# A change to a kernel

A Trainium2 kernel in Tile for eight cores. Each change is traced through the code before it is run; then its result is given, and at the end why.

## The inputs

From the reference program:

~~~python
D_MODEL = 1024
BATCH = 1
SEQ = 512
DEPTH = 1
HG_HEADS = 4
HG_KDIM = 128
HG_VDIM = 128
HG_WIDTH = HG_HEADS * HG_KDIM
HG_CHUNK = 64
ATT_GROUPS = ((128, 1), (512, 4), (2048, 16))
ATT_HEADS_PER_GROUP = 4
ATT_HEAD_DIM = 128
N_ATT_HEADS = ATT_HEADS_PER_GROUP * len(ATT_GROUPS)
ATT_QKV_WIDTH = N_ATT_HEADS * ATT_HEAD_DIM
ATT_WIDTH = ATT_HEADS_PER_GROUP * ATT_HEAD_DIM
ATT_BLOCK = 128
ALIBI_MAX = 8.0
COL_WIDTHS = (HG_WIDTH, HG_WIDTH, HG_HEADS * HG_VDIM, HG_HEADS * HG_VDIM,
              ATT_QKV_WIDTH, ATT_QKV_WIDTH, ATT_QKV_WIDTH, D_MODEL, D_MODEL)
IN_COLS = sum(COL_WIDTHS)
D_FF = 2816
CONV_W = 3
N_MOD = 6
EPS = 1e-6
kernel_name = "hybrid_hgrn2_dilated_attn_convffn_adaln"
_drawn_inputs = setup_float32
def setup_float32(seed: int = 0) -> dict:
    key = jax.random.key(0)
    ks = jax.random.split(key, 18)
    nrm = jax.random.normal
    f32 = jnp.float32
    D = D_MODEL
    return {
        "x": nrm(ks[0], (BATCH, SEQ, D), f32),
        "c": nrm(ks[1], (BATCH, D), f32),
        "w_ada": nrm(ks[2], (DEPTH, D, N_MOD * D), f32) * (0.5 * D ** -0.5),
        "b_ada": nrm(ks[3], (DEPTH, N_MOD * D), f32) * 0.01,
        "g_norm_mix": 1.0 + 0.02 * nrm(ks[4], (DEPTH, D), f32),
        "w_in": nrm(ks[5], (DEPTH, D, IN_COLS), f32) * D ** -0.5,
        "lb_logits": 0.1 * nrm(ks[6], (DEPTH + 1, HG_WIDTH), f32),
        "g_hg_norm": 1.0 + 0.02 * nrm(ks[7], (DEPTH, HG_HEADS, HG_VDIM), f32),
        "w_branch_a": nrm(ks[8], (DEPTH, HG_HEADS * HG_VDIM, D), f32) * (HG_HEADS * HG_VDIM) ** -0.5,
        "w_branch_b": nrm(ks[9], (DEPTH, ATT_WIDTH, D), f32) * ATT_WIDTH ** -0.5,
        "w_out": nrm(ks[10], (DEPTH, D, D), f32) * D ** -0.5,
        "g_norm_ffn": 1.0 + 0.02 * nrm(ks[11], (DEPTH, D), f32),
        "w_up": nrm(ks[12], (DEPTH, D, 2 * D_FF), f32) * D ** -0.5,
        "conv_w": nrm(ks[13], (DEPTH, CONV_W, D_FF), f32) * CONV_W ** -0.5,
        "conv_b": 0.01 * nrm(ks[14], (DEPTH, D_FF), f32),
        "w_down": nrm(ks[15], (DEPTH, D_FF, D), f32) * D_FF ** -0.5,
        "g_final": 1.0 + 0.02 * nrm(ks[16], (D,), f32),
    }
def setup_float32(seed=0):
    import zlib
    import numpy as np
    out = dict(_drawn_inputs(seed))
    spreads = {}
    factors = {'b_ada': 3.143,
     'g_norm_mix': 4.412,
     'lb_logits': 8.0,
     'g_hg_norm': 7.074,
     'g_norm_ffn': 13.767,
     'conv_b': 39.059,
     'g_final': 8.287}
    for name, (base, spread) in spreads.items():
        noise = np.random.default_rng([zlib.crc32(name.encode()), seed]).standard_normal(out[name].shape)
        drawn = base * np.exp(spread * noise) if base else spread * noise
        out[name] = __import__('jax').numpy.asarray(drawn.astype(out[name].dtype))
    for name, factor in factors.items():
        out[name] = (out[name] * factor).astype(out[name].dtype)
    return out
def setup_inputs():
    return {k: jnp.asarray(v).astype(jnp.bfloat16) for k, v in setup_float32(0).items()}
~~~

## The kernel

This version passes the check below. Parts that the changes do not touch are left out, as marked.

~~~python
import contextlib
import numpy as np
import ml_dtypes
from concourse.libnrt import PhysicalAddress, get_dma_mask_from_physical, logical_to_physical_core_id
from concourse import mybir
import concourse.bass as bass
BF = mybir.dt.bfloat16
F32 = mybir.dt.float32
AF = mybir.ActivationFunctionType
OP = mybir.AluOpType
ENG = mybir.EngineType
G8 = [list(range(8))]
EPS = 1e-6
NEG = -1e30
def input_shard_spec():
    e = ("core_a", "core_b", "hbm")
    return {"conv_w": (None, None, e), "conv_b": (None, e)}
def hgrn_consts():
    t = np.arange(128)
    T = np.zeros((8, 128, 128), np.float32)
    T[0] = (t[:, None] <= t[None, :])
    for li, n in enumerate((64, 32, 16, 8, 4)):
# ... lines 23 to 37 left out
    M = np.zeros((3, 128, 128), np.float32)
    s, q = t[:, None], t[None, :]
    M[0] = (s // 16 == q // 16) & (s % 16 < 8) & (q % 16 >= 8)
    M[1] = (s // 8 == q // 8) & (s % 8 < 4) & (q % 8 >= 4)
    M[2] = (s // 4 == q // 4) & (s <= q)
    ident = np.eye(128, dtype=np.float32)
    allc = np.concatenate([T, M], 0).transpose(1, 0, 2).reshape(128, 11 * 128)
    return np.concatenate([ident, -ident, allc], 1).astype(ml_dtypes.bfloat16)
def attn_bias():
    out = np.zeros((4, 128, 8, 128), np.float32)
# ... lines 48 to 60 left out
def arm_tables():
    out = np.zeros((8, 128, 2048), ml_dtypes.bfloat16)
    h = hgrn_consts()[:, 256:]
    bias = attn_bias()
    for r in range(8):
        if r % 2 == 0:
            out[r, :, 0:11 * 128] = h
        else:
            out[r] = np.ascontiguousarray(bias[r // 2]).view(ml_dtypes.bfloat16)
    return out.reshape(1024, 2048)
MAN = {ENG.SP, ENG.PE, ENG.Activation, ENG.DVE}
def kernel(tc, ins, outs):
    es = contextlib.ExitStack()
    with es:
        es.enter_context(tc.manual_schedule(engines=MAN))
        body(tc, ins, outs, es)
def body(tc, ins, outs, es):
    nc = tc.nc
    V, A, P, T, S = nc.vector, nc.scalar, nc.gpsimd, nc.tensor, nc.sync
# ... lines 80 to 83 left out
    def after(inst, target):
        t = getattr(target, "ins", target)
        tc.add_manual_dep(inst.ins, t.name, sync_dep)
    w_in = ins["w_in"][0].rearrange("(k p) c -> p k c", p=128)
    w_ada = ins["w_ada"][0].rearrange("(k p) c -> p k c", p=128)
    pool = es.enter_context(tc.sbuf_pool(name="main", bufs=1))
    mid_es = contextlib.ExitStack()
    mid = mid_es.enter_context(tc.sbuf_pool(name="mid", bufs=1))
    def tl(shape, dt, name):
        return pool.tile(shape, dt, name=name)
    def ml(shape, dt, name):
        return mid.tile(shape, dt, name=name)
    def rows(name):
        h = ins[name]
        ap = h[:] if len(h.shape) == 1 else h[:, :].flatten() if len(h.shape) == 2 else h[:, :, :].flatten()
        return ap.rearrange("(a b) -> a b", b=128)
    pk1 = tl([76, 128], BF, "pk1")
    S.dma_start(out=pk1[0:8, :], in_=rows("c"))
    idn = tl([128, 256], BF, "idn")
    A.dma_start(out=idn[:], in_=idn_d[:, :])
    ident, nident = idn[:, 0:128], idn[:, 128:256]
    xf = [ml([128, 1024], BF, f"xf{i}") for i in range(4)]
    for i in range(3):
        A.dma_start(out=xf[i][:], in_=ins["x"][0][i * 128:(i + 1) * 128, :])
    ones = tl([128, 128], BF, "ones")
    V.memset(ones[:], 1.0)
# ... lines 110 to 115 left out
    LNEXP = "natural_log_exp_and_others"
    A.preload_act_table_set("sigmoid_and_others")
    pid = nc.partition_id()
    odd = nc.snap(pid % 2)
    pj = pid // 2
    wada1 = ml([128, 8, 256], BF, "wada1")
    S.dma_start(out=wada1[:], in_=w_ada[:, :, bass.ds(pid * 256, 256)])
    S.dma_start(out=xf[3][:], in_=ins["x"][0][384:512, :])
    S.dma_start(out=pk1[8:16, :], in_=rows("g_norm_mix"))
    S.dma_start(out=pk1[16:64, :], in_=rows("b_ada"))
    S.dma_start(out=pk1[64:72, :], in_=rows("lb_logits"))
    S.dma_start(out=pk1[72:76, :], in_=rows("g_hg_norm"))
# ... lines 128 to 134 left out
    identf = tl([128, 128], F32, "identf")
    P.tensor_copy(identf[:], ident)
    pairf = tl([128, 128], BF, "pairf")
    for h in range(2):
        P.tensor_tensor(out=pairf[:, 64 * h:64 * h + 64], in0=ident[:, 0:64], in1=ident[:, 64:128], op=OP.add)
    onesf = tl([128, 64], F32, "onesf")
    P.memset(onesf[:], 1.0)
# ... lines 142 to 148 left out
    def lnexp(out, src, n):
        A.activation(out, src, AF.Ln, bias=epsb[0:out.shape[0], :], scale=1.0 / n)
        A.activation(out, out, AF.Exp, scale=-0.5)
    def warm(ps, n):
        for _ in range(n):
            T.matmul(ps[:], lhsT=ones[:], rhs=wrm[:], start=True, stop=True)
    pj_es = contextlib.ExitStack()
    qj = pj_es.enter_context(tc.psum_pool(name="pjps", bufs=1))
    pjt = [qj.tile([128, 512], F32, name=f"pj{i}") for i in range(2)]
    pjn = [0]
    def pj_tile():
        pjn[0] += 1
        return pjt[(pjn[0] - 1) % 2]
    with tc.sbuf_pool(name="ph0", bufs=1) as p0, tc.psum_pool(name="ps0", bufs=1) as q0:
        junk = q0.tile([128, 512], F32, name="junk")
        sm0 = q0.tile([128, 512], F32, name="sm0")
# ... lines 165 to 167 left out
        tpx = [q0.tile([128, 2, 512], BF, name=f"tpx{k}") for k in range(4)]
        warm(junk, 8)
        sgc = p0.tile([8, 128], F32, name="sgc")
        A.activation(sgc[:], pk1[0:8, :], AF.Sigmoid)
        cs = p0.tile([8, 128], BF, name="cs")
        V.tensor_tensor(out=cs[:], in0=pk1[0:8, :], in1=sgc[:], op=OP.mult)
        T.transpose(tpc, cs[:], ident[0:8, 0:8])
        warm(junk, 4)
        m1 = p0.tile([128, 2], F32, name="m1")
        ssa = p0.tile([128, 8], F32, name="ssa")
        rrt = p0.tile([128, 4], F32, name="rrt")
        m1c = None
        def stats(i):
            sq = p0.tile([128, 1024], BF, name=f"sq{i}")
            A.activation(sq[:, 0:576], xf[i][:, 0:576], AF.Square, accum_out=ssa[:, 2 * i:2 * i + 1])
            V.tensor_tensor_reduce(out=sq[:, 576:1024], in0=xf[i][:, 576:1024], in1=xf[i][:, 576:1024], scale=1.0,
                                   scalar=1024 * EPS, op0=OP.mult, op1=OP.add, accum_out=ssa[:, 2 * i + 1:2 * i + 2])
        def rstd(i):
            V.tensor_tensor(out=rrt[:, i:i + 1], in0=ssa[:, 2 * i:2 * i + 1], in1=ssa[:, 2 * i + 1:2 * i + 2], op=OP.add)
            return P.tensor_tensor(out=rrt[:, i:i + 1], in0=rrt[:, i:i + 1], in1=mh[:, 0:1], op=OP.pow)
        def norm(i):
            xn = p0.tile([128, 1024], BF, name=f"xn{i}")
            V.tensor_scalar(out=xn[:], in0=xf[i][:], scalar1=rrt[:, i:i + 1], scalar2=32.0, op0=OP.mult, op1=OP.mult)
            for k in range(8):
                T.transpose(tpx[k // 2][:, k % 2, i * 128:(i + 1) * 128], xn[:, k * 128:(k + 1) * 128], ident)
        stats(0)
        V.tensor_copy(scb[:], tpc)
# ... lines 195 to 202 left out
        norm(1)
        m1c = A.copy(m1[:], mps)
        stats(2)
        stats(3)
        rstd(2)
        lastpow = rstd(3)
        warm(junk, 4)
        T.transpose(tp1, pk1[:], ident[0:76, 0:76])
        V.tensor_copy(v1[:], tp1)
        norm(2)
        norm(3)
        with tc.collective(replica_groups=G8, shared_outs=[m1all[:]], sems=1, stream="m") as cc:
            (r,) = cc.sems
            inc = cc.remote_dma_broadcast_einops(m1all[:], m1[:], remote_sem=r, repeat="R p f -> S p R f")
            m1t = cc.last_trigger
            cc.wait_inc(r, inc, acquire=[m1all[:]])
        after(P.memset(fo, 0.0), lastpow)
        segs = []
        ev = (512, 0, 1024, 1536, 6656, 7168, 7680, 8192, 8192)
        od = [2048 + (3 * ti + g) * 512 for ti, g in ((0, 0), (1, 0), (0, 1), (1, 1), (0, 2), (1, 2), (2, 0), (2, 1), (2, 2))]
        armt = ml([128, 2048], BF, "armt")
        for i in range(9):
            w = ml([128, 8, 128], BF, f"seg{i}")
            off = pj * 128 + odd * (od[i] - ev[i]) + ev[i]
            if i == 8:
                pass
            elif i == 1:
                S.dma_start(out=w[:, 0:4], in_=w_in[:, 0:4, bass.ds(off, 128)])
                after(S.dma_start(out=w[:, 4:8], in_=w_in[:, 4:8, bass.ds(off, 128)]), m1c)
            else:
                S.dma_start(out=w[:], in_=w_in[:, :, bass.ds(off, 128)])
            segs.append(w)
            if i == 2:
                S.dma_start(out=armt[:], in_=arm_d[bass.ds(pid * 128, 128), :])
        mv = m1all[:].rearrange("p r i -> p (r i)")
        V.tensor_tensor(out=Bm[:], in0=mv[:, 0:8], in1=v1[:, 16:24], op=OP.add)
        V.tensor_tensor(out=Am[:], in0=mv[:, 8:16], in1=v1[:, 24:32], op=OP.add)
        V.scalar_tensor_tensor(out=Am[:], in0=Am[:], scalar=1.0, in1=v1[:, 8:16], op0=OP.add, op1=OP.mult)
        for k in range(8):
            if k in (2, 3, 6):
                A.activation(hT[:, k, :], tpx[k // 2][:, k % 2, :], AF.Identity, bias=Bm[:, k:k + 1], scale=Am[:, k:k + 1])
            else:
                V.tensor_scalar(out=hT[:, k, :], in0=tpx[k // 2][:, k % 2, :], scalar1=Am[:, k:k + 1],
                                scalar2=Bm[:, k:k + 1], op0=OP.mult, op1=OP.add)
    pj01 = []
    for w in segs[0:2]:
        ps = pj_tile()
        order = (0, 1, 2, 4, 3, 5, 6, 7)
        for k in order:
            T.matmul(ps[:], lhsT=w[:, k, :], rhs=hT[:, k, :], start=(k == 0), stop=(k == 7))
        pj01.append(ps)
    def pdma(**kw):
        after(P.dma_start(**kw), m1t)
    xs = tl([64, 1024], BF, "xs")
    pdma(out=xs[:], in_=ins["x"][0][bass.ds(pid * 64, 64), :])
    pdma(out=pk2[0:8, :], in_=rows("g_norm_ffn"))
    gfin = tl([128, 512], BF, "gfin")
    for h in range(2):
        pdma(out=gfin[64 * h:64 * h + 64, :], in_=ins["g_final"][h * 512:(h + 1) * 512].partition_broadcast(64))
    cwd, cbd = ins["conv_w"][0], ins["conv_b"]
    pdma(out=pk2[16:22, :], in_=cwd[:, 0:256].rearrange("t (i c) -> t i c", c=128))
    pdma(out=pk2[22:25, 0:96], in_=cwd[:, 256:352])
    pdma(out=pk2[25:27, :], in_=cbd[:, 0:256].rearrange("t (i c) -> (t i) c", c=128))
    pdma(out=pk2[27:28, 0:96], in_=cbd[:, 256:352])
    wada2 = tl([128, 8, 512], BF, "wada2")
    wab = tl([128, 8, 1024], BF, "wab")
    wout = tl([128, 8, 1024], BF, "wout")
    wup = tl([128, 8, 736], BF, "wup")
    wo_d = ins["w_out"][0].rearrange("(k p) c -> p k c", p=128)
    wu_d = ins["w_up"][0].rearrange("(k p) c -> p k c", p=128)
    def bulk(arm):
        if arm == "a":
            S.dma_start(out=segs[8][:], in_=w_in[:, :, bass.ds(pj * 128 + od[8], 128)])
        S.dma_start(out=wada2[:], in_=w_ada[:, :, bass.ds(pid * 512 + 2048, 512)])
        S.dma_start(out=wab[:, 0:4, :], in_=ins["w_branch_a"][0].rearrange("(h p) c -> p h c", p=128))
        S.dma_start(out=wab[:, 4:8, :], in_=ins["w_branch_b"][0].rearrange("(h p) c -> p h c", p=128))
        S.dma_start(out=wout[:, :, 0:512], in_=wo_d[:, :, 0:512])
        S.dma_start(out=wout[:, :, 512:768], in_=wo_d[:, :, 512:768])
        if arm == "h":
            S.dma_start(out=wout[:, :, 768:1024], in_=wo_d[:, :, 768:1024])
            S.dma_start(out=wup[:, 0:3, 0:352], in_=wu_d[:, 0:3, bass.ds(pid * 352, 352)])
        else:
            S.dma_start(out=wout[:, 0:4, 768:1024], in_=wo_d[:, 0:4, 768:1024])
    m2 = tl([128, 4], F32, "m2")
    def mod2(q, tag, bufs=1):
        ps = q.tile([128, 4], F32, name="mps2", tag=tag, bufs=bufs)
        for i in range(4):
            for k in range(8):
                T.matmul(ps[:, i:i + 1], lhsT=wada2[:, k, i * 128:(i + 1) * 128], rhs=scb[:, k:k + 1],
                         start=(k == 0), stop=(k == 7))
        A.copy(m2[:], ps[:])
    yr = tl([128, 8, 64], BF, "yr")
    grs = [tl([128, 8, 128], BF, f"gr{n}") for n in range(2)]
    m2all = tl([128, 8, 4], F32, "m2all")
    x2 = tl([128, 8, 64], BF, "x2")
    x2a = tl([128, 8, 64], F32, "x2a")
    x2n = tl([128, 8, 64], BF, "x2n")
    v2 = tl([128, 28], F32, "v2")
    xT = tl([128, 8, 64], BF, "xT")
    g1p = tl([128, 8], F32, "g1p")
    g2p = tl([128, 8], F32, "g2p")
    A2 = tl([128, 8], F32, "A2")
    B2 = tl([128, 8], F32, "B2")
    g2s = tl([128, 512], F32, "g2s")
    tiles = [(0, 128), (128, 128), (256, 128), (384, 128), (512, 128), (640, 64)]
    wds = (128, 128, 96)
    hk = (0, 1, 2, 4, 6, 8)
    h2 = [tl([128, 8, hk[h + 1] - hk[h], 64], BF, f"h2{h}") for h in range(5)]
    hd = [h.rearrange("p r k t -> p r (k t)") for h in h2]
    hkt = [(h, k - hk[h]) for h in range(5) for k in range(hk[h], hk[h + 1])]
    hts = []
    def phase2(cc, arm, ybi):
        sy, sm = cc.sems[0], cc.sems[2]
        hts.clear()
        trig = {}
        def send_y():
            inc = cc.remote_dma_broadcast_einops(yr[:], yb[:], remote_sem=sy, rearrange="R p S f -> S p R f")
            trig["y"] = cc.last_trigger
            cc.wait_inc(sy, inc, acquire=[yr[:]])
        def send_g(n):
            sg = cc.sems[1 if n == 0 else 10]
            w = 128 if arm == "h" else 4
            inc = cc.remote_dma_broadcast_einops(grs[n][:, :, 0:w], gss[n][:].rearrange("p s c t -> p s (c t)")[:, :, 0:w],
                                                 remote_sem=sg, rearrange="R p S f -> S p R f")
            cc.wait_inc(sg, inc, acquire=[grs[n][:]])
        def send_m():
            inc = cc.remote_dma_broadcast_einops(m2all[:], m2[:], remote_sem=sm, repeat="R p f -> S p R f")
            trig["m"] = cc.last_trigger
            cc.wait_inc(sm, inc, acquire=[m2all[:]])
        if arm == "a":
            send_g(0)
            send_g(1)
            send_y()
            send_m()
        else:
            send_g(0)
            send_m()
            send_y()
            send_g(1)
        yt_, m2t = trig["y"], trig["m" if arm == "a" else "y"]
        if arm == "h":
            after(S.dma_start(out=wup[:, 3:6, 0:352], in_=wu_d[:, 3:6, bass.ds(pid * 352, 352)]), ybi)
            after(S.dma_start(out=wup[:, 6:8, 0:352], in_=wu_d[:, 6:8, bass.ds(pid * 352, 352)]), m2t)
        else:
            after(S.dma_start(out=wout[:, 4:8, 768:1024], in_=wo_d[:, 4:8, 768:1024]), ybi)
            S.dma_start(out=wup[:, :, 0:352], in_=wu_d[:, :, bass.ds(pid * 352, 352)])
        S.dma_start(out=wup[:, :, 384:736], in_=wu_d[:, :, bass.ds(pid * 352 + 2816, 352)])
        with tc.sbuf_pool(name=f"ph2{arm}", bufs=1, reuse_waits="tile") as p2, tc.psum_pool(name=f"ps2{arm}", bufs=1, reuse_waits="tile") as q2:
            phase2_body(p2, q2, cc)
    mg = tl([128, 8, 64], BF, "mg")
    t1 = tl([128, 8, 64], BF, "t1")
    t2 = tl([128, 8, 64], BF, "t2")
    g2t = tl([8, 128], F32, "g2t")
    brs = [tl([128, 4, 64], BF, f"brs{i}") for i in range(2)]
    sq2 = tl([128, 8, 64], BF, "sq2")
    ri = tl([128, 64], F32, "ri")
    def phase2_body(p2, q2, cc):
        tpb_ = q2.tile([128, 1024], BF, name="tpb")
        oT = [pjt[i][:, 0:256].rearrange("p (a b) -> p a b", a=4) for i in range(2)]
        g2b = q2.tile([128, 512], F32, name="g2b")
        bra = [g2b[:, 0:256].rearrange("p (a t) -> p a t", a=4), q2.tile([128, 4, 64], F32, name="bra1")]
        brb = [q2.tile([128, 4, 64], F32, name=f"brb{i}") for i in range(2)]
        msc = q2.tile([128, 512], F32, name="msc")
        tpb = tpb_
        junk = tpb[:].bitcast(F32)
        tp2 = tpb[:, 0:28]
        tpr = tpb[:, 512:1024].rearrange("p (k t) -> p k t", k=8)
        T.transpose(tp2, pk2[:], ident[0:28, 0:28])
        for k in range(8):
            T.transpose(tpr[:, k, :], xs[:, k * 128:(k + 1) * 128], ident[0:64, 0:64])
        A.copy(xT[:], tpr)
        A.copy(v2[:], tp2)
        warm(msc[:], 4)
        for pos in range(8):
            ct = (pos % 2) * 4 + pos // 2
            for h in range(4):
                T.matmul(bra[pos // 4][:, pos % 4, :], lhsT=wab[:, h, ct * 128:(ct + 1) * 128], rhs=yr[:, 2 * h, :],
                         start=(h == 0), stop=(h == 3))
            for h in range(4):
                T.matmul(brb[pos // 4][:, pos % 4, :], lhsT=wab[:, 4 + h, ct * 128:(ct + 1) * 128], rhs=yr[:, 2 * h + 1, :],
                         start=(h == 0), stop=(h == 3))
        m2v = m2all[:].rearrange("p r i -> p (r i)")
        V.tensor_tensor(out=g1p[:], in0=m2v[:, 0:8], in1=v1[:, 32:40], op=OP.add)
        V.tensor_scalar(out=g1p[:], in0=g1p[:], scalar1=1.0, scalar2=None, op0=OP.add)
        V.tensor_tensor(out=B2[:], in0=m2v[:, 8:16], in1=v1[:, 40:48], op=OP.add)
        V.tensor_tensor(out=A2[:], in0=m2v[:, 16:24], in1=v1[:, 48:56], op=OP.add)
        V.tensor_tensor(out=g2p[:], in0=m2v[:, 24:32], in1=v1[:, 56:64], op=OP.add)
        V.tensor_scalar(out=g2p[:], in0=g2p[:], scalar1=1.0, scalar2=None, op0=OP.add)
        gv = [g[:].rearrange("p (j e) f -> p j e f", e=2) for g in grs]
        A.copy(brs[0][:], brb[0][:])
        T.transpose(msc[0:8, 256:384], g2p[:], identf[:])
        for qt in range(2):
            A.copy(brs[1][:, 2 * qt:2 * qt + 2, :], bra[1][:, 2 * qt:2 * qt + 2, :])
        A.copy(g2t[:], msc[0:8, 256:384])
        A.preload_act_table_set("abs_reciprocal_sqrt_and_small")
        bas, bbs = [bra[0], brs[1]], [brs[0], brb[1]]
# ... lines 399 to 401 left out
            def sl(x):
                return x.rearrange("p (j c) t -> p j (c t)", c=2)
            def am():
                V.tensor_tensor(out=sl(t1[:, lo:hi]), in0=sl(bas[hf][:, l:l + n]), in1=ga, op=OP.mult)
            def bm():
                V.tensor_tensor(out=sl(t2[:, lo:hi]), in0=sl(bbs[hf][:, l:l + n]), in1=gb, op=OP.mult)
# ... lines 408 to 410 left out
        V.scalar_tensor_tensor(out=A2[:], in0=A2[:], scalar=1.0, in1=v2[:, 0:8], op0=OP.add, op1=OP.mult)
        for eh, lo, hi in ((0, 0, 4), (1, 0, 4), (0, 4, 6), (0, 6, 8), (1, 4, 6), (1, 6, 8)):
            for e in range(4 * eh, 4 * eh + 4):
                for pos in range(lo, hi):
                    ct = (pos % 2) * 4 + pos // 2
                    T.matmul(oT[eh][:, e % 4, :], lhsT=wout[:, ct, e * 128:(e + 1) * 128], rhs=mg[:, pos, :],
                             start=(e % 4 == 0 and pos == 0), stop=(pos == 7), skip_group_check=True)
        for e in range(8):
            h, n = e // 4, e % 4
            T.matmul(g2b[64 * h:64 * h + 64, n * 128:(n + 1) * 128], lhsT=identf[0:8, e:e + 1].broadcast_to([8, 64]), rhs=g2t[:],
                     start=True, stop=True, skip_group_check=True)
        ssp = msc[:, 64:128]
        for eh in range(2):
            sl = slice(4 * eh, 4 * eh + 4)
            V.tensor_tensor(out=t1[:, sl, :], in0=oT[eh], in1=g1p[:, sl].unsqueeze(2).broadcast_to([128, 4, 64]), op=OP.mult)
            V.tensor_tensor(out=x2[:, sl, :], in0=t1[:, sl, :], in1=xT[:, sl, :], op=OP.add)
            A.activation(sq2[:, sl, :], x2[:, sl, :], AF.Square)
            for e in range(4 * eh, 4 * eh + 4):
                T.matmul(ssp, lhsT=ones[:], rhs=sq2[:, e, :], start=(e == 0), stop=(e == 7))
        V.tensor_tensor(out=x2a[:], in0=x2[:], in1=A2[:].unsqueeze(2).broadcast_to([128, 8, 64]), op=OP.mult)
        A.activation(ri[:], ssp, AF.Abs_reciprocal_sqrt, bias=epsb[:], scale=1.0 / 1024)
        A.copy(g2s[:], g2b[:])
        for h in range(5):
            sl = slice(hk[h], hk[h + 1])
            n = hk[h + 1] - hk[h]
            V.tensor_tensor(out=x2a[:, sl, :], in0=x2a[:, sl, :], in1=ri[:].unsqueeze(1).broadcast_to([128, n, 64]), op=OP.mult)
            V.tensor_tensor(out=x2n[:, sl, :], in0=x2a[:, sl, :], in1=B2[:, sl].unsqueeze(2).broadcast_to([128, n, 64]), op=OP.add)
            r = cc.sems[(3, 4, 5, 6, 11)[h]]
            inc = cc.remote_dma_broadcast_einops(hd[h], x2n[:, sl, :].rearrange("p k t -> p (k t)"),
                                                 remote_sem=r, repeat="R p f -> S p R f")
            if h == 2:
                hts.append(cc.last_trigger)
            cc.wait_inc(r, inc, acquire=[hd[h]])
    ar = tl([128, 3, 8, 64], BF, "ar")
    yt = tl([128, 512], BF, "yt")
    def ffn(cc, arm):
        with tc.sbuf_pool(name=f"late{arm}", bufs=1, reuse_waits="tile") as late:
            ffn_body(cc, arm, late)
    def half(n):
        return xf[n // 2][:, 512 * (n % 2):512 * (n % 2) + 512]
    def ffn_body(cc, arm, late):
        wdn = late.tile([128, 3, 8, 1024], BF, name="wdn")
        wd_d = ins["w_down"][0].rearrange("(r c) d -> c r d", r=8)
        def load_wdn(n, lo=0, hi=2, c0=0, c1=1024):
            c, h = n // 4, 2 * (n % 4)
            wdt = (128, 128, 96)[c]
            return S.dma_start(out=wdn[0:wdt, c, h + lo:h + hi, c0:c1], in_=wd_d[c * 128:c * 128 + wdt, h + lo:h + hi, c0:c1])
        load_wdn(0)
        load_wdn(1)
        d = load_wdn(2, 0, 1)
        load_wdn(2, 1, 2)
        for t in hts:
            after(d, t)
        for n in range(3, 7):
            load_wdn(n)
        load_wdn(7, 0, 1)
        with tc.sbuf_pool(name=f"ph3{arm}", bufs=1, reuse_waits="tile") as p3, tc.psum_pool(name=f"ps3{arm}", bufs=1, reuse_waits="tile") as q3:
            up = [q3.tile([128, 512], F32, name=f"up{i}") for i in range(6)]
            dnh = [pjt[0][:, 0:384], up[1][:, 0:128]]
            cuts = (0, 384, 512)
            cv = pjt[1]
            x2t = pjt[0][:, 0:256].bitcast(BF)
            for e in range(8):
                h, n = e // 4, e % 4
                T.transpose(x2t[64 * h:64 * h + 64, n * 128:(n + 1) * 128], x2[:, e, :], ident)
            x2s = p3.tile([128, 512], BF, name="x2s")
            A.copy(x2s[:], x2t)
            A.copy(wup[:, :, 352:384], wup[:, :, 704:736])
            A.preload_act_table_set("gelu_apprx_tanh_and_others")
            warm(up[5], 6)
            ugs = []
            for i in range(3):
                ug = p3.tile([128, 514], BF, name=f"ug{i}")
                V.memset(ug[:, 0:2], 0.0)
                ugs.append(ug)
            def up_mm(i, lo, hi):
                o, wdt = tiles[i]
                for k in range(lo, hi):
                    if i == 5:
                        for th in range(2):
                            T.matmul(up[5][64 * th:64 * th + 64, 0:256].rearrange("p (r t) -> p r t", r=4), lhsT=wup[:, k, o:o + 64],
                                     rhs=h2[hkt[k][0]][:, 4 * th:4 * th + 4, hkt[k][1], :], start=(k == 0), stop=(k == 7),
                                     skip_group_check=True)
                        continue
                    T.matmul(up[i][0:wdt, :].rearrange("p (r t) -> p r t", r=8), lhsT=wup[:, k, o:o + wdt],
                             rhs=h2[hkt[k][0]][:, :, hkt[k][1], :], start=(k == 0), stop=(k == 7))
            for i in range(6):
                up_mm(i, 0, 1)
            for i in range(6):
                up_mm(i, 1, 2)
            for i in range(6):
                up_mm(i, 2, 8)
            ats = []
            y0s = []
            def conv(i):
                wdt = wds[i]
                ug = ugs[i]
                A.copy(ug[0:wdt, 2:514], up[i][0:wdt, :])
                cw = [16 + 2 * t + i if i < 2 else 22 + t for t in range(3)] + [25 + i]
                if i < 2:
                    y0, y1, y2 = [half(m + 3 * i) for m in range(3)]
                else:
                    y0, y1, y2 = [p3.tile([128, 512], BF, name=f"cv{m}") for m in range(3)]
                    z = p3.tile([128, 512], BF, name="cv3")
                w0, w1, w2, wb = [v2[0:wdt, c:c + 1] for c in cw]
                if i == 0:
                    V.tensor_scalar(out=y0[0:wdt, :], in0=ug[0:wdt, 2:514], scalar1=w2, scalar2=wb, op0=OP.mult, op1=OP.add)
                else:
                    A.activation(y0[0:wdt, :], ug[0:wdt, 2:514], AF.Identity, scale=w2, bias=wb)
                V.scalar_tensor_tensor(out=y1[0:wdt, :], in0=ug[0:wdt, 1:513], scalar=w1, in1=y0[0:wdt, :], op0=OP.mult, op1=OP.add)
                y0s.append(y2)
                def last():
                    if i < 2:
                        V.scalar_tensor_tensor(out=y2[0:wdt, :], in0=ug[0:wdt, 0:512], scalar=w0, in1=y1[0:wdt, :],
                                               op0=OP.mult, op1=OP.add)
                    else:
                        A.activation(z[0:wdt, :], ug[0:wdt, 0:512], AF.Copy, scale=w0)
                        V.tensor_tensor(out=y2[0:wdt, :], in0=z[0:wdt, :], in1=y1[0:wdt, :], op=OP.add)
                return last
            gls = []
            def gelu(i):
                wdt = wds[i]
                gl = half(6 + i) if i < 2 else p3.tile([128, 512], BF, name="gl2")
                A.activation(gl[0:wdt, :], y0s[i][0:wdt, :], AF.Gelu_apprx_tanh)
                gls.append(gl)
            def mul(i):
                wdt = wds[i]
                gl = gls[i]
                aT = p3.tile([128, 8, 64], BF, name=f"aT{i}")
                av = aT[:].rearrange("p s t -> p (s t)")
                if i == 2:
                    V.tensor_tensor(out=av[64:96, :], in0=up[2][96:128, :], in1=gl[64:96, :], op=OP.mult)
                    for th in range(2):
                        sl = slice(256 * th, 256 * th + 256)
                        m = V.tensor_tensor(out=av[0:64, sl], in0=up[5][64 * th:64 * th + 64, 0:256], in1=gl[0:64, sl], op=OP.mult)
                else:
                    m = V.tensor_tensor(out=av, in0=up[3 + i][:], in1=gl[:], op=OP.mult)
                ats.append(m)
                r = cc.sems[7 + i]
# ... lines 550 to 561 left out
            mul(2)
            after(load_wdn(7, 1, 2), ats[0])
            load_wdn(8, 0, 1)
            after(load_wdn(8, 1, 2), ats[1])
            load_wdn(9)
            after(load_wdn(10), ats[2])
            load_wdn(11)
            A.preload_act_table_set("abs_reciprocal_sqrt_and_small")
            def down(i, R, banks):
                wdt = wds[i]
                for j in banks:
                    for h in range(2):
                        T.matmul(dnh[j][64 * h:64 * h + 64, :], lhsT=ar[0:wdt, i, R, :],
                                 rhs=wdn[0:wdt, i, R, h * 512 + cuts[j]:h * 512 + cuts[j + 1]],
                                 start=(i == 0 and R == 0), stop=(i == 2 and R == 7), skip_group_check=True)
            for i, banks, lo, hi in ((0, (0, 1), 0, 8), (1, (0,), 0, 8), (1, (1,), 0, 8), (2, (0,), 0, 8), (2, (1,), 0, 8)):
                for R in range(lo, hi):
# ... lines 579 to 581 left out
            sq3 = p3.tile([128, 512], BF, name="sq3")
            ss3 = p3.tile([128, 2], BF, name="ss3")
# ... lines 584 to 596 left out
            r3 = p3.tile([128, 1], F32, name="r3")
            A.activation(r3[:], s3p, AF.Abs_reciprocal_sqrt, bias=epsb[:], scale=1.0 / 1024)
            V.tensor_tensor(out=x3m, in0=x3, in1=gfin[:], op=OP.mult)
            V.tensor_scalar(out=yt[:], in0=x3m, scalar1=r3[:], scalar2=None, op0=OP.mult)
    with tc.collective(replica_groups=G8, shared_outs=[yr[:], grs[0][:], grs[1][:], m2all[:], *[h[:] for h in h2], ar[:]], sems=12, stream="y") as cc:
        with tc.If(odd == 1, preferred_fallthrough_block=True, label="arm") as cmp:
            pjn[0] = 2
            bulk("a")
            ybi = attn_arm(tc, nc, segs, pj01, pj_tile, armt, hT, ident, nident, ones, yb, mod2)
            phase2(cc, "a", ybi)
            ffn(cc, "a")
        with cmp.Else():
            pjn[0] = 2
            bulk("h")
            ybi = hgrn_arm(tc, nc, segs, pj01, pj_tile, armt, pj, hT, v1, ident, ones, gss, yb, lnexp, mod2)
            phase2(cc, "h", ybi)
            ffn(cc, "h")
    with tc.collective(replica_groups=G8, shared_outs=[fo], sems=1, stream="o") as cc:
        (r,) = cc.sems
        for arm in tc.SwitchCoreId([mybir.EngineType.Pool]):
# ... lines 617 to 621 left out
            if rank:
                cc.remote_dma(fo[:, rank], yt[:], remote_sem=r, pid=pa.pnc, routing_id=pa.rid,
                              dma_engine_mask=masks[rank])
            else:
# ... lines 626 to 628 left out
    S.dma_start(out=outs[0][0][0:64, :].rearrange("t (h n) -> h t n", h=2), in_=yt[:])
    for h in range(2):
        S.dma_start(out=od_[h][:, 1:8, :], in_=fo[64 * h:64 * h + 64, 1:8])
    mid_es.close()
    pj_es.close()
def hgrn_arm(tc, nc, segs, pj01, pj_tile, armt, pj, hT, v1, ident, ones, gss, yb, lnexp, mod2):
    V, A, P, T, S = nc.vector, nc.scalar, nc.gpsimd, nc.tensor, nc.sync
    def lv(i):
        return armt[:, i * 128:(i + 1) * 128]
    def mk(i):
        return armt[:, (8 + i) * 128:(9 + i) * 128]
    with tc.sbuf_pool(name="hg", bufs=1, reuse_waits="tile") as p, tc.psum_pool(name="hgps", bufs=1, reuse_waits="tile") as q:
        wf, wq, wi, wg = segs[0:4]
        wgt = segs[4:8]
        def proj(w):
            ps = pj_tile()
            for k in range(8):
                T.matmul(ps[:], lhsT=w[:, k, :], rhs=hT[:, k, :], start=(k == 0), stop=(k == 7))
            return ps
        def bt(shape, name, dt=BF):
            return p.tile(shape, dt, name=name)
# ... lines 650 to 652 left out
        hgs = bt([128, 1], "hgs", F32)
        V.tensor_copy(lbj[:], lbt[:, bass.ds(pj, 1)])
        V.tensor_copy(hgs[:], v1[:, bass.ds(pj + 72, 1)])
        V.tensor_scalar(out=hgs[:], in0=hgs[:], scalar1=0.5, scalar2=None, op0=OP.mult)
        lb = bt([128, 1], "lb", F32)
# ... lines 658 to 676 left out
        sa = q.tile([128, 4, 128], F32, name="sa", tag="sa", bufs=1)
        V.memset(sa[:].rearrange("p c t -> p (c t)"), 0.0)
        tlf = q.tile([128, 4, 128], BF, name="tlf", tag="tt", bufs=1)
        for c in range(4):
            T.transpose(tlf[:, c, :], lfT[:, c * 128:(c + 1) * 128], ident)
        pv = pj_tile()[:].rearrange("p (a b) -> p a b", a=4)
        for c in range(4):
# ... lines 684 to 688 left out
        vt = bt([128, 4, 128], "vt")
        A.copy(vt[:], pv)
        def level(i):
            ps = q.tile([128, 4, 128], F32, name="dl", tag="dl", bufs=2)
            for c in range(4):
                T.matmul(ps[:, c, :], lhsT=lf[:, c, :], rhs=lv(i), start=True, stop=True)
            return ps
        def ex(ps, nm, scale=1.0, dt=BF):
            e = bt([128, 512], nm, dt)
            A.activation(e[:], ps[:].rearrange("p c t -> p (c t)"), AF.Exp, scale=scale)
            return e
        def gate(s):
            pp = proj(wgt[s])
            th = bt([128, 512], f"th{s}", F32)
            return pp, th
        def gate_act(s, pp, th):
            A.activation(th[:], pp[:], AF.Tanh, scale=0.5)
            P.tensor_scalar(out=gss[s // 2][:, :, s % 2, :], in0=th[:].rearrange("p (s t) -> p s t", s=8), scalar1=0.5, scalar2=0.5,
                            op0=OP.mult, op1=OP.add)
        coarse = {}
        def coarse_mul(n, e):
            nb = 512 // (2 * n)
            kk = bt([128, nb, n], f"kk{n}")
            qq = bt([128, nb, n], f"qq{n}")
            ev = e[:].rearrange("p (b h n) -> p b h n", h=2, n=n)
            kv = kT[:].rearrange("p (b h n) -> p b h n", h=2, n=n)
            qv = qT[:].rearrange("p (b h n) -> p b h n", h=2, n=n)
            V.tensor_tensor(out=kk[:], in0=kv[:, :, 0, :], in1=ev[:, :, 0, :], op=OP.mult)
            V.tensor_tensor(out=qq[:], in0=qv[:, :, 1, :], in1=ev[:, :, 1, :], op=OP.mult)
            coarse[n] = (kk, qq)
        def coarse_mm(n):
            kk, qq = coarse[n]
            for b in range(512 // (2 * n)):
                c, s0 = b * 2 * n // 128, b * 2 * n % 128
                T.matmul(sa[s0:s0 + n, c, s0 + n:s0 + 2 * n], lhsT=kk[:, b, :], rhs=qq[:, b, :], start=True, stop=True,
                         skip_group_check=True)
        fine = {}
        def fine_mul(i, e, e2):
            kk = bt([128, 512], f"fk{i}")
            qq = bt([128, 512], f"fq{i}")
            V.tensor_tensor(out=kk[:], in0=kT[:], in1=e2[:], op=OP.mult)
            V.tensor_tensor(out=qq[:], in0=qT[:], in1=e[:], op=OP.mult)
            fine[i] = (kk, qq)
        pts = []
        def fine_mm(i):
            kk, qq = fine[i]
            sm = q.tile([128, 4, 128], F32, name="sm", tag="dl" if i == 5 else "sm", bufs=2 if i == 5 else 1)
            for c in range(4):
                T.matmul(sm[:, c, :], lhsT=kk[:, c * 128:(c + 1) * 128], rhs=qq[:, c * 128:(c + 1) * 128], start=True, stop=True)
            pt = bt([128, 4, 128], f"pt{i}")
            V.tensor_tensor(out=pt[:], in0=sm[:], in1=mk(i - 4).unsqueeze(1).broadcast_to([128, 4, 128]), op=OP.mult)
            pts.append(pt)
        o = q.tile([128, 4, 128], F32, name="o", tag="o", bufs=1)
# ... lines 742 to 754 left out
        tkd = q.tile([128, 4, 128], BF, name="tkd", tag="tt", bufs=1)
        for c in range(3):
            T.transpose(tkd[:, c, :], kd[:, c * 128:(c + 1) * 128], ident)
        kdt = bt([128, 3, 128], "kdt")
        coarse_mul(32, e32)
# ... lines 760 to 770 left out
        upd = q.tile([128, 3, 128], F32, name="upd", tag="tt", bufs=1)
        for c in range(3):
            T.matmul(upd[:, c, :], lhsT=kdt[:, c, :], rhs=vt[:, c, :], start=True, stop=True)
        coarse_mul(16, e16)
        l5 = level(5)
        f5 = ex(l5, "f5")
        def pj_part(ps, w, lo, hi):
            for k in range(lo, hi):
                T.matmul(ps[:], lhsT=w[:, k, :], rhs=hT[:, k, :], start=(k == 0), stop=(k == 7))
        us = bt([128, 3, 128], "us", F32)
        A.copy(us[:], upd[:])
        st = [us[:, 0, :]] + [bt([128, 128], f"st{c}", F32) for c in (1, 2)]
        fine_mul(4, f4, f4)
# ... lines 784 to 789 left out
        pa = bt([128, 4, 128], "pa")
        A.copy(pa[:], sa[:])
        stb = [bt([128, 128], f"stb{c}") for c in range(3)]
        P.tensor_copy(stb[0][:], st[0][:])
# ... lines 794 to 809 left out
        for c in range(4):
            for n, pt in enumerate([pa] + pts[0:2]):
                T.matmul(o[:, c, :], lhsT=vt[:, c, :], rhs=pt[:, c, :], start=(c == 0 and n == 0), stop=False, skip_group_check=True)
        for c in range(4):
            if c:
                T.matmul(o[:, c, :], lhsT=stb[c - 1][:], rhs=qi[:, c * 128:(c + 1) * 128], start=False, stop=False, skip_group_check=True)
        for c in range(4):
            T.matmul(o[:, c, :], lhsT=vt[:, c, :], rhs=pts[2][:, c, :], start=False, stop=True, skip_group_check=True)
        pj_part(pp2, wgt[2], 3, 8)
        A.preload_act_table_set("natural_log_exp_and_others")
# ... lines 820 to 824 left out
        ss = q.tile([128, 512], F32, name="ss", tag="tt", bufs=1)
        pp3 = pj_tile()
        T.matmul(ss[:], lhsT=ones[:], rhs=o2[:], start=True, stop=True)
        pj_part(pp3, wgt[3], 0, 8)
        rl = bt([128, 512], "rl", F32)
        lnexp(rl[:], ss[:], 128)
        ybi = V.tensor_tensor(out=yb[:].rearrange("p s t -> p (s t)"), in0=og[:], in1=rl[:], op=OP.mult)
        A.preload_act_table_set("sigmoid_and_others")
        for s, pp in ((2, pp2), (3, pp3)):
            A.activation(gss[s // 2][:, :, s % 2, :], pp[:].rearrange("p (s t) -> p s t", s=8), AF.Sigmoid)
        return ybi
def attn_arm(tc, nc, segs, pj01, pj_tile, armt, hT, ident, nident, ones, yb, mod2):
    V, A, P, T, S = nc.vector, nc.scalar, nc.gpsimd, nc.tensor, nc.sync
    with tc.sbuf_pool(name="at", bufs=1, reuse_waits="tile") as p, tc.psum_pool(name="atps", bufs=1, reuse_waits="tile") as q:
        wt = dict(zip([(0, 0), (1, 0), (0, 1), (1, 1), (0, 2), (1, 2), (2, 0), (2, 1), (2, 2)], segs))
        bt = armt[:].bitcast(F32).rearrange("p (a b) -> p a b", b=128)
        def view(x, g, i):
            if g == 0:
                return x[:, i * 128:(i + 1) * 128]
            return x.rearrange("p (l r) -> p r l", r=4)[:, i, :]
        mx = p.tile([128, 12], F32, name="mx")
        junk = p.tile([128, 256], F32, name="junk")
        qt, kt, vt = {}, {}, {}
        A.preload_act_table_set("natural_log_exp_and_others")
        def qk(ti, g):
# ... lines 850 to 855 left out
            d = p.tile([128, 512], BF, name=f"qk{ti}{g}")
# ... lines 857 to 859 left out
            else:
                A.copy(d[:], ps[:])
                kt[g] = d
        def values(g):
            pv = pj_tile()[:].rearrange("p (a b) -> p a b", a=4)
            for i in range(4):
                for k in range(8):
                    T.matmul(pv[:, i, :], lhsT=view(hT[:, k, :], g, i), rhs=wt[2, g][:, k, :], start=(k == 0), stop=(k == 7))
            v = p.tile([128, 4, 128], BF, name=f"v{g}")
            A.copy(v[:], pv[:])
            vt[g] = v
        def smax0():
            sp = [q.tile([128, 512], F32, name="s", tag="s", bufs=4) for _ in range(2)]
            dst = {0: sp[1][:, 256:384], 1: sp[0][:, 0:256], 2: sp[0][:, 256:512], 3: sp[1][:, 0:256]}
            for n in range(4):
                lo = max(n - 1, 0) * 128
                T.matmul(dst[n], lhsT=qt[0][:, n * 128:(n + 1) * 128], rhs=kt[0][:, lo:(n + 1) * 128], start=True, stop=True)
            for n in range(4):
                b = bt[:, 1, :] if n == 0 else bt[:, 0:2, :].rearrange("p a b -> p (a b)")
                V.tensor_tensor_reduce(out=junk[:, 0:128 if n == 0 else 256], in0=dst[n], in1=b, scale=1.0, scalar=-3e38,
                                       op0=OP.add, op1=OP.max, accum_out=mx[:, n:n + 1])
        def smax(g):
            sp = q.tile([128, 512], F32, name="s", tag="s", bufs=4)
            for i in range(4):
                T.matmul(sp[:, i * 128:(i + 1) * 128], lhsT=view(qt[g][:], g, i), rhs=view(kt[g][:], g, i), start=True, stop=True)
            for i in range(4):
                V.tensor_tensor_reduce(out=junk[:, 0:128], in0=sp[:, i * 128:(i + 1) * 128], in1=bt[:, 1 + g, :],
                                       scale=1.0, scalar=-3e38, op0=OP.add, op1=OP.max, accum_out=mx[:, 4 * g + i:4 * g + i + 1])
        pvs = {}
        def values_part(g, tiles):
            if g not in pvs:
                pvs[g] = pj_tile()[:].rearrange("p (a b) -> p a b", a=4)
            for i in tiles:
                for k in range(8):
                    T.matmul(pvs[g][:, i, :], lhsT=view(hT[:, k, :], g, i), rhs=wt[2, g][:, k, :], start=(k == 0), stop=(k == 7))
        def values_done(g):
            v = p.tile([128, 4, 128], BF, name=f"v{g}")
            (V.tensor_copy if g == 2 else A.copy)(v[:], pvs[g])
            vt[g] = v
        qk(0, 0)
# ... lines 900 to 910 left out
        mb = p.tile([128, 8], BF, name="mb")
# ... lines 912 to 915 left out
        for g in range(2):
            rw = q.tile([128, 512], F32, name="s_row", tag="s", bufs=4)
            for i in range(4):
                T.matmul(view(rw[:], g, i), lhsT=mb[:, 4 * g + i:4 * g + i + 1].broadcast_to([128, 128]), rhs=nident, start=True, stop=True,
                         skip_group_check=True)
            rows.append(rw)
        nm = p.tile([128, 512], BF, name="nm")
        nm1 = p.tile([128, 512], F32, name="nm1")
        A.copy(nm1[:], rows[0][:])
        V.tensor_tensor(out=nm[:], in0=nm1[:], in1=rows[1][:], op=OP.min)
        values_part(1, (1, 2, 3))
# ... lines 927 to 930 left out
        for j, key in enumerate(keys):
            row = slice(32 * j, 32 * j + 1)
            pss[key] = q.tile([128, 4, 128], F32, name="s_t", tag="s", bufs=4)
            if key in ("cur", "prev"):
                T.matmul(pss[key][:].rearrange("p a b -> p (a b)"), lhsT=ones[row, :], rhs=nm[row, :], start=True, stop=False,
                         skip_group_check=True)
            else:
                T.matmul(pss[key][:], lhsT=ones[row, :], rhs=nm[row, :].rearrange("p (l r) -> p r l", r=4), start=True, stop=False,
                         skip_group_check=True)
        def scores(key):
            g = 0 if key in ("cur", "prev") else key
            ps = pss[key]
            lo = 1 if key == "prev" else 0
            for i in range(lo, 4):
                ki = i - 1 if key == "prev" else i
                T.matmul(ps[:, i, :], lhsT=view(kt[g][:], g, ki), rhs=view(qt[g][:], g, i), start=False, stop=True,
                         skip_group_check=True)
            bi = {"prev": 4, "cur": 5, 1: 6, 2: 7}[key]
            sb = p.tile([128, 4, 128], F32, name=f"sb{key}")
            V.tensor_tensor(out=sb[:, lo:4, :], in0=ps[:, lo:4, :],
                            in1=bt[:, bi, :].unsqueeze(1).broadcast_to([128, 4 - lo, 128]), op=OP.add)
            pt = p.tile([128, 4, 128], BF, name=f"pt{key}")
            A.activation(pt[:, lo:4, :], sb[:, lo:4, :], AF.Exp)
# ... lines 954 to 956 left out
        z = q.tile([128, 512], F32, name="z", tag="z", bufs=1)
        o = q.tile([128, 512], F32, name="o", tag="o", bufs=1)
        jobs = [("cur", 0, i) for i in range(4)] + [("prev", 0, i) for i in range(1, 4)] + [(1, 1, i) for i in range(4)] + [(2, 2, i) for i in range(4)]
        def zsum(lo, hi):
            for n in range(lo, hi):
                key, g, i = jobs[n]
                T.matmul(view(z[:], g, i), lhsT=ones[:], rhs=pts[key][:, i, :], start=(n == 0), stop=(n == len(jobs) - 1),
                         skip_group_check=True)
        values_part(2, (0, 1, 2))
        zsum(0, 11)
# ... lines 967 to 969 left out
        lz = p.tile([128, 512], F32, name="lz")
        A.activation(lz[:], z[:], AF.Ln)
        A.activation(lz[:], lz[:], AF.Exp, scale=-1.0)
        for n, (key, g, i) in enumerate(jobs):
            ki = i - 1 if key == "prev" else i
            T.matmul(view(o[:], g, i), lhsT=vt[g][:, ki, :], rhs=pts[key][:, i, :], start=(n == 0), stop=(n == len(jobs) - 1),
                     skip_group_check=True)
        ybi = V.tensor_tensor(out=yb[:].rearrange("p s t -> p (s t)"), in0=o[:], in1=lz[:], op=OP.mult)
        mod2(q, "s", 4)
        return ybi
~~~

## The check

Each version is built for the chip and then run in the instruction-level simulator with its race detector on. The run must end, and the outputs must be finite and agree with the reference within bounds. A version can fail by a data race, a semaphore race, a deadlock, NaN or inf, wrong values, a read of memory that it has not written, or a refusal by the build. The simulator fills memory that was never written with NaN and refuses most reads of bytes that still belong to an earlier tile. Tile gives a tile its slot at its first write; tiles of one tag take their slots in the order in which the code first writes them, while other ready work may be reordered; a deadlock over slots is found when the kernel is built.

## Change 1, to the kernel above

~~~diff
--- before.py
+++ after.py
@@ -257,8 +257,8 @@
     pdma(out=xs[:], in_=ins["x"][0][bass.ds(pid * 64, 64), :])
     pdma(out=pk2[0:8, :], in_=rows("g_norm_ffn"))
     gfin = tl([128, 512], BF, "gfin")
-    for h in range(2):
-        pdma(out=gfin[64 * h:64 * h + 64, :], in_=ins["g_final"][h * 512:(h + 1) * 512].partition_broadcast(64))
+    gf2 = tl([2, 512], BF, "gf2")
+    pdma(out=gf2[:], in_=ins["g_final"].rearrange("(h n) -> h n", h=2))
     cwd, cbd = ins["conv_w"][0], ins["conv_b"]
     pdma(out=pk2[16:22, :], in_=cwd[:, 0:256].rearrange("t (i c) -> t i c", c=128))
     pdma(out=pk2[22:25, 0:96], in_=cwd[:, 256:352])
@@ -280,9 +280,9 @@
         S.dma_start(out=wout[:, :, 512:768], in_=wo_d[:, :, 512:768])
         if arm == "h":
             S.dma_start(out=wout[:, :, 768:1024], in_=wo_d[:, :, 768:1024])
-            S.dma_start(out=wup[:, 0:3, 0:352], in_=wu_d[:, 0:3, bass.ds(pid * 352, 352)])
+            S.dma_start(out=wup[:, 0:4, 0:352], in_=wu_d[:, 0:4, bass.ds(pid * 352, 352)])
         else:
-            S.dma_start(out=wout[:, 0:4, 768:1024], in_=wo_d[:, 0:4, 768:1024])
+            S.dma_start(out=wout[:, :, 768:1024], in_=wo_d[:, :, 768:1024])
     m2 = tl([128, 4], F32, "m2")
     def mod2(q, tag, bufs=1):
         ps = q.tile([128, 4], F32, name="mps2", tag=tag, bufs=bufs)
@@ -341,11 +341,10 @@
             send_g(1)
         yt_, m2t = trig["y"], trig["m" if arm == "a" else "y"]
         if arm == "h":
-            after(S.dma_start(out=wup[:, 3:6, 0:352], in_=wu_d[:, 3:6, bass.ds(pid * 352, 352)]), ybi)
-            after(S.dma_start(out=wup[:, 6:8, 0:352], in_=wu_d[:, 6:8, bass.ds(pid * 352, 352)]), m2t)
+            after(S.dma_start(out=wup[:, 4:7, 0:352], in_=wu_d[:, 4:7, bass.ds(pid * 352, 352)]), ybi)
+            after(S.dma_start(out=wup[:, 7:8, 0:352], in_=wu_d[:, 7:8, bass.ds(pid * 352, 352)]), m2t)
         else:
-            after(S.dma_start(out=wout[:, 4:8, 768:1024], in_=wo_d[:, 4:8, 768:1024]), ybi)
-            S.dma_start(out=wup[:, :, 0:352], in_=wu_d[:, :, bass.ds(pid * 352, 352)])
+            after(S.dma_start(out=wup[:, :, 0:352], in_=wu_d[:, :, bass.ds(pid * 352, 352)]), ybi)
         S.dma_start(out=wup[:, :, 384:736], in_=wu_d[:, :, bass.ds(pid * 352 + 2816, 352)])
         with tc.sbuf_pool(name=f"ph2{arm}", bufs=1, reuse_waits="tile") as p2, tc.psum_pool(name=f"ps2{arm}", bufs=1, reuse_waits="tile") as q2:
             phase2_body(p2, q2, cc)
@@ -457,8 +456,8 @@
             return S.dma_start(out=wdn[0:wdt, c, h + lo:h + hi, c0:c1], in_=wd_d[c * 128:c * 128 + wdt, h + lo:h + hi, c0:c1])
         load_wdn(0)
         load_wdn(1)
-        d = load_wdn(2, 0, 1)
-        load_wdn(2, 1, 2)
+        load_wdn(2, 0, 1)
+        d = load_wdn(2, 1, 2)
         for t in hts:
             after(d, t)
         for n in range(3, 7):
@@ -476,6 +475,8 @@
             x2s = p3.tile([128, 512], BF, name="x2s")
             A.copy(x2s[:], x2t)
             A.copy(wup[:, :, 352:384], wup[:, :, 704:736])
+            T.matmul(up[4][:], lhsT=ident[0:2, 0:2].unsqueeze(2).broadcast_to([2, 2, 64]), rhs=gf2[:], start=True, stop=True)
+            A.copy(gfin[:], up[4][:])
             A.preload_act_table_set("gelu_apprx_tanh_and_others")
             warm(up[5], 6)
             ugs = []
~~~

### Trace

1. Hunks in order.
 - Hunk 1: two Pool DMAs that broadcast `g_final` halves into `gfin` go; one DMA fills a new main tile `gf2`, [2, 512] bf16.
 - Hunk 2: in `bulk`, arm "h" loads `wup` k 0:4 instead of 0:3; arm "a" loads all eight planes of `wout[..., 768:1024]` instead of four.
 - Hunk 3: in `phase2`, arm "h" loads `wup` 4:7 after `ybi` and 7:8 after `m2t`; arm "a" drops the second `wout` DMA and puts its `wup` DMA after `ybi`.
 - Hunk 4: the dependency handle `d` moves from `load_wdn(2, 0, 1)` to `load_wdn(2, 1, 2)`.
 - Hunk 5: a matmul into `up[4]` and `A.copy(gfin[:], up[4][:])` enter `ffn_body`.

2. Hunk 1, bytes. `g_final` has 1024 elements, so `rearrange("(h n) -> h n", h=2)` gives [2, 512], row h being elements 512h to 512h+511. The destination `gf2[:]` has the same shape and dtype, with no cast. The Pool queue may issue it. `pdma` still ties it to `m1t`, a trigger already issued by Pool code above, so no later event is awaited. Growth is 1024 bytes per partition in "main"; the total cannot be formed, because several tiles are in omitted lines. The printed large ones include `wada2` 8 KiB, `wab` 16, `wout` 16, `wup` 11.5, `wdn` 48, and `segs` 18, with many small ones.

3. Who else read what the removed DMAs wrote? The only printed reader of `gfin` is `V.tensor_tensor(out=x3m, in0=x3, in1=gfin[:], op=OP.mult)` near the end of `ffn_body`. Its new writer is the copy in the same call of `ffn_body`, and both `ffn(cc, "a")` and `ffn(cc, "h")` run that copy. A core therefore writes `gfin` on whichever arm it takes. `gf2` is written before the `If`, as `xs` is, and read within both arms.

4. Hunk 2 and 3, coverage for arm "h". The planes of `wup[:, k, 0:352]` are 0:4 in `bulk`, then 4:7, then 7:8. Trips k=0, 3, 4, 6, 7 each fall in exactly one DMA, with source slice equal to destination slice. The right half, `384:736`, is unchanged. `up_mm` reads every k, and its tracked dependency covers whichever DMA wrote it.

5. Coverage for arm "a". `wout` columns 0:512, 512:768 and 768:1024 now all come with `[:, :, ...]`, so planes 0 to 7 are present; the second piece is no longer needed. `wup[:, :, 0:352]` still comes whole. No pair of these DMAs overlaps, so their completion order on the sixteen engines does not matter.

6. Can `after(..., ybi)` in arm "a" hang the sync queue? `ybi` is the DVE product in `attn_arm`, returned after `z` and `o`. It needs `segs`, including `segs[8]`, which `bulk("a")` issues first on S; and `armt`, issued earlier. `mod2` needs `wada2`, issued in `bulk` too. Nothing behind the waiting DMA on S feeds `ybi`. The old code had that wait on a `wout` piece at the same queue position, so the order of the wait among S instructions is the same; the inputs just traced close it independently.

7. Arm "h": S waits for `ybi`, then for `m2t = trig["y"]`. `send_y` needs `yb`, whose writer is `ybi`; `send_m` needs `wada2`, already issued. Neither needs `wup`. So S moves on.

8. Hunk 4. S now issues `load_wdn(0)`, `(1)`, both halves of 2, with only the last waiting for `hts`. `hts` receives the trigger of h == 2, which depends on `x2n`, hence on `wout`, `yr`, `m2all`, `xs` and `pk2`. All S DMAs for those precede. No cycle arises. The planes of n=2 are c=0, h=4: `lo=0,hi=1` writes 4, `lo=1,hi=2` writes 5; the data is unchanged. The early three-quarters of the loads go into `wdn`, whose slot is guarded by `late`'s `reuse_waits="tile"`, and no wait on a trigger was what made those bytes free.

9. Hunk 5, operands. `ident[0:2, 0:2]` is 2 partitions by 2 columns; `unsqueeze(2).broadcast_to([2, 2, 64])` is [[row, 2], [1, 2], [0, 64]], 128 stationary columns. The moving operand is `gf2[:]`, [2, 512] bf16, same two partitions, start partition 0. Output is `up[4][:]`, [128, 512] F32, one 2 KiB bank. By the Trainium skill's PSUM page, one matmul output must stay in one bank with at most 512 fp32 columns; this is exactly 512.

10. Value: column m = 64h + j holds identity column h, so output row m is sum over k of ident[k, h] * gf2[k, n] = gf2[h, n]. Row 0 gives g_final[n]; row 63 the same; row 64 gives g_final[512+n]; row 127 the same. That is what the removed `partition_broadcast(64)` loop placed in rows 0:64 and 64:128. Products by 1 and 0 of finite bf16 values are exact in fp32, and the copy back to bf16 is exact.

11. Is the three-level stationary pattern legal? Partition comes from dim 0 with one row per step, and later dims are element steps, as the SBUF page of the Trainium skill demands. A zero step in a stationary operand also appears in `identf[0:8, e:e+1].broadcast_to([8, 64])`. Two free levels in a stationary operand appear nowhere else in the printed lines, and the Trainium skill does not say that a matmul's stationary operand must be flat. This remains the residual doubt, for a builder check rather than for the data.

12. Bank ownership. `q3` has six `up` tiles beside two `pjt` tiles: eight banks. The new matmul is the first write to `up[4]`; its bank belonged to a `ps2` tile, by equal order `brb[1]`, last read by the branch products before `mg`. `reuse_waits="tile"` makes the first write wait for that tile's readers, and `x2` is already finished before PE's preceding transposes. No stale-owner access results.

13. Reuse of `up[4]`: `up_mm(4, 0, 1)` writes it with `start=(k == 0)`, true, after ScalarE's copy. Tile orders this write after the read, by tracking the same tile; PE pauses for ACT. The start clears the bank's bits and overwrites, so g values do not leak into the up-projection. `warm(up[5], 6)` is another bank.

14. Could that wait close a cycle? ACT order is `x2s` copy, `wup[:, :, 352:384]` copy, `gfin` copy. The second waits for the `384:736` DMA, issued on S in `phase2` before any `load_wdn`. The matmul waits for `gf2`'s DMA on Pool, issued long before. Neither depends on a later PE instruction. ACT copies to `gfin` with partitions 0:128 on both sides, all bytes written by the matmul.

15. Semaphores: the collective's sems and increments are untouched; the DMA completions are Tile's own. Omitted lines of `phase2_body` and `ffn_body` hide some readers of `up` and `x3`, but `up[4]` is rewritten from k=0 as shown.

16. No fault follows from the printed lines. The riskiest new access is the matmul through `up[4]`; its overwrite is closed by `start=(k == 0)` in `up_mm` and the tracked read by `A.copy(gfin[:], up[4][:])`. A pass is forecast, with a small doubt about the builder's view of the three-level stationary operand.

Verdict before the run: it passes the check (chance of passing: 85 in 100).

### Result

The version was refused by the build.

~~~text
AssertionError: matmul: the stationary operand (lhsT) lowers to [[256, 2], [1, 2], [0, 64]], which must be a [K, M] pattern with exactly one free dimension (got 3 dims including the partition dim); slice or rearrange lhsT so its free dims merge (the compiler back end: "RHS AP can only have one free dimension")
~~~

## Trying a fix

Step 11 raised exactly this. The message's [[256, 2], [1, 2], [0, 64]] is `lhsT` of the new matmul into `up[4]`: two free dimensions, steps 1 and 0, which cannot merge. A repair needs one per operand; two matmuls, one identity column each, supply it as the `g2b` loop does.

~~~diff
--- before.py
+++ after.py
@@ -476,5 +476,7 @@
             A.copy(x2s[:], x2t)
             A.copy(wup[:, :, 352:384], wup[:, :, 704:736])
-            T.matmul(up[4][:], lhsT=ident[0:2, 0:2].unsqueeze(2).broadcast_to([2, 2, 64]), rhs=gf2[:], start=True, stop=True)
+            for h in range(2):
+                T.matmul(up[4][64 * h:64 * h + 64, :], lhsT=ident[0:2, h:h + 1].broadcast_to([2, 64]), rhs=gf2[:],
+                         start=True, stop=True, skip_group_check=True)
             A.copy(gfin[:], up[4][:])
             A.preload_act_table_set("gelu_apprx_tanh_and_others")
~~~

Each stationary operand now has partitions plus one free dimension of 64 at step 0. Row half h of `up[4]` receives `gf2` row h. The two starts clear different quadrants, so neither disturbs the other, and the copy follows both. No tile is added. The remaining risk is a fault that the early refusal hid, such as the space for `gf2` or a wait in omitted lines; the printed dependencies show none. Chance of passing: 87 in 100.

The patched version passed the check.

The run confirms that the build accepts the split operand and that the whole patched version passes the check; it was not run on a chip. The patch cures the fault for the check and adds no order beyond what the one matmul already needed. It keeps every hunk and gives up only the single instruction, now two. The load and dependency moves in hunks 2 to 4 passed together with it; no run tested them alone.

## Why change 1 failed

Outside DoubleRow, a matmul's stationary operand must be a [K, M] pattern with one free dimension; the build's message gives this rule for this plain bf16 matmul. Two free dimensions, each with a count above 1, merge only when the outer step equals the inner step times the inner count, and the broadcast made that product 0. Before the change, `gfin` was filled by two partition-broadcast DMAs, so no stationary operand was involved.

On a chip. The build refuses this version, so no program exists and nothing reaches a chip.

The trace in hindsight. Step 9 wrote the right pattern, and step 11 asked whether it is legal, then left it as "the residual doubt"; step 16 reduced the point to "a small doubt". A form with no precedent in the printed lines deserved more weight than that.

The printed lines held a warning. Broadcast stationary operands elsewhere, `identf[0:8, e:e + 1].broadcast_to([8, 64])` and `mb[:, 4 * g + i:4 * g + i + 1].broadcast_to([128, 128])`, have one free dimension, and the former fills `g2b` in 64-partition halves. Two free dimensions appear on moving operands, such as `h2[hkt[k][0]][:, 4 * th:4 * th + 4, hkt[k][1], :]`, and on outputs, so their use there says nothing for `lhsT`.

Step 8's "three-quarters" holds only for the four loads it lists, three of which go early: before the wait on `hts`, S issues loads for 5 of the 24 planes of `wdn` (2 + 2 + 1). Step 12 names `brb[1]` as the earlier owner of the bank by creation order alone; no printed line settles that pairing. Neither bears on the refusal, and the patched version passed with both the load order and the bank use unchanged.

To carry over. When a change broadcasts a matmul's stationary operand, write out its [step, count] list and check that everything after the partition dim merges into one free dimension; a zero-step repeat inside a stepped dimension does not.
